# A change to a kernel

A Trainium2 kernel in raw Bass. Each change is traced through the code before it is run; then its result is given, and at the end why.

## The inputs

From the reference program:

~~~python
D_MODEL = 1024
BATCH = 1
SEQ = 128
DEPTH = 2
DEC_BATCH = 1
DEC_SEQ = 256
PAST_LEN = 128
GRID_W = 64
N_ATTN_LAYERS = (DEPTH + 1) // 2
N_HYENA_LAYERS = DEPTH // 2
MLA_HEADS = 8
Q_RANK = 384
KV_RANK = 128
NOPE_DIM = 64
ROPE_DIM = 32
V_DIM = 64
QK_DIM = NOPE_DIM + ROPE_DIM
ROPE_THETA = 10000.0
NA_HEADS = 8
NA_HEAD_DIM = 64
NA_KH = 8
NA_KW = 16
NA_KBW = 2 * NA_KW
NA_WIDTH = NA_HEADS * NA_HEAD_DIM
ATTN_IN = Q_RANK + KV_RANK + ROPE_DIM + 3 * NA_WIDTH
ATTN_OUT = MLA_HEADS * V_DIM + NA_WIDTH
Q_BLOCK = 128
HY_ORDER = 2
HY_BANDS = 8
HY_EMB = 1 + 2 * HY_BANDS
HY_FF = 64
HY_SHORT = 3
HY_TARGET = 1e-2
HY_FAST_DECAY = 0.3
HY_SLOW_DECAY = 1.5
HY_MOD_SHIFT = 0.05
N_GROUPS = 4
EXPERTS_PER_GROUP = 8
N_EXPERTS = N_GROUPS * EXPERTS_PER_GROUP
TOP_K = 2
D_EXPERT = 256
EPS = 1e-6
NEG_INF = -1e30
kernel_name = 'hybrid_mla_natten_hyena_hmoe_step'
~~~

The reference program's inputs, by name, type and shape:

~~~text
x_prompt: float32 [1, 128, 1024]
x_sample: float32 [1, 256, 1024]
cache_mla_ckv: float32 [1, 1, 128, 128]
cache_mla_krope: float32 [1, 1, 128, 32]
cache_na_k: float32 [1, 1, 128, 8, 64]
cache_na_v: float32 [1, 1, 128, 8, 64]
c: float32 [1, 1024]
c_ctx: float32 [1024]
ada_w: float32 [2, 1024, 6144]
ada_b: float32 [2, 6144]
norm_mix: float32 [2, 1024]
norm_ffn: float32 [2, 1024]
attn_w_in: float32 [1, 1024, 2080]
mla_q_norm: float32 [1, 384]
mla_kv_norm: float32 [1, 128]
mla_w_q_up: float32 [1, 384, 768]
mla_w_kv_up: float32 [1, 128, 1024]
mla_q_gain: float32 [1, 96]
mla_k_gain: float32 [1, 96]
na_q_gain: float32 [1, 64]
na_k_gain: float32 [1, 64]
na_rpb: float32 [1, 8, 15, 31]
attn_w_out: float32 [1, 1024, 1024]
hy_w_in: float32 [1, 1024, 3072]
hy_b_in: float32 [1, 3072]
hy_conv_w: float32 [1, 3, 3072]
hy_conv_b: float32 [1, 3072]
hy_filt_w1: float32 [1, 17, 64]
hy_filt_b1: float32 [1, 64]
hy_filt_freq: float32 [1, 2, 64]
hy_filt_w2: float32 [1, 64, 64]
hy_filt_b2: float32 [1, 64]
hy_filt_w3: float32 [1, 64, 4096]
hy_skip: float32 [1, 2, 1024]
hy_w_out: float32 [1, 1024, 1024]
moe_w_group: float32 [2, 1024, 4]
moe_b_group: float32 [2, 4]
moe_w_router: float32 [2, 1024, 32]
moe_b_router: float32 [2, 32]
moe_w_gate: float32 [2, 32, 1024, 256]
moe_w_up: float32 [2, 32, 1024, 256]
moe_w_down: float32 [2, 32, 256, 1024]
~~~

## The kernel

This version passes the check below. Parts that the changes do not touch are left out, as marked.

~~~python
import math
from contextlib import ExitStack
import numpy as np
import concourse.bass as bass
from concourse import mybir
F32 = mybir.dt.float32
I32 = mybir.dt.int32
ALU = mybir.AluOpType
ACT = mybir.ActivationFunctionType
AX = mybir.AxisListType.X
P = 128
D = 1024
KC = D // P
SEQ, DEC = 128, 256
T = (SEQ + DEC) // P
NTOK = T * P
PAST = 128
NH = 8
QR, KVR, NOPE, ROPE, VD = 384, 128, 64, 32, 64
QK = NOPE + ROPE
NAD = 64
NAW = NH * NAD
WIN0 = QR + KVR + ROPE
GRID_W, ROWS = 64, DEC // 64
# ... lines 25 to 27 left out
NG, EPG = 4, 8
NE = NG * EPG
# ... lines 30 to 36 left out
MSLOT = 4608
ESLOT = 6144
RING = 0
RW = RING + 3 * MSLOT
# ... lines 41 to 43 left out
MODO = HTO + T * D
WORK = MODO + 6 * D
# ... lines 46 to 50 left out
MROWO = CTO + 256
# ... lines 52 to 104 left out
class Signal:
    def __init__(self, sem):
        self.sem, self.count = sem, 0
    def by(self, ins, i):
        assert i == self.count, (i, self.count)
        self.count += 1
        ins.then_inc(self.sem, 1)
    def at(self, eng, i):
        eng.wait_ge(self.sem, i + 1)
# ... lines 114 to 116 left out
    def by(self, ins, i):
        self.whole.by(ins, i * self.step + self.offset)
    def at(self, eng, i):
        self.whole.at(eng, i * self.step + self.offset)
class Chain:
    def __init__(self, eng, sem):
        self.eng, self.sem, self.n = eng, sem, 0
    def __call__(self, ins):
        self.n += 1
        ins.then_inc(self.sem, 1)
        self.eng.wait_ge(self.sem, self.n)
def build(nc, a, stage=99):
    ctx = ExitStack()
    with ctx:
        sb = ctx.enter_context(nc.sbuf_tensor("arena", [P, TOTAL], F32))
        ps = ctx.enter_context(nc.psum_tensor("banks", [P, 8, 512], F32))
        mod_d = nc.dram_tensor("mod_rows", (2, 2, 6 * D), F32).ap()
        names = {}
        def sig(name):
            if name not in names:
                names[name] = Signal(ctx.enter_context(nc.semaphore(name)))
            return names[name]
# ... lines 139 to 147 left out
        def sem(name):
            return ctx.enter_context(nc.semaphore(name))
        def v(off, *dims):
            n = int(np.prod(dims))
            ap = sb[:, off:off + n]
            if len(dims) == 2:
                return ap.rearrange("p (a b) -> p a b", a=dims[0])
            if len(dims) == 3:
                return ap.rearrange("p (a b c) -> p a b c", a=dims[0], b=dims[1])
            if len(dims) == 4:
                return ap.rearrange("p (a b c d) -> p a b c d", a=dims[0], b=dims[1], c=dims[2])
            return ap
        def bc(ap, n, at=1):
# ... lines 161 to 171 left out
        ident, upper, ones = tab[:, 0:128], tab[:, 128:256], tab[:, 256:384]
# ... lines 173 to 177 left out
        mrow = v(MROWO, 6, P)
# ... lines 179 to 183 left out
        negmax, rsum = st[:, 88:96], st[:, 96:104]
# ... lines 185 to 191 left out
        def item(n, *dims):
            return v(RING + (n % 3) * MSLOT, *dims)
        def expert(s):
            o = RING + s * ESLOT
            gu = v(o, 2, KC, DE)
            return gu, v(o + 2 * KC * DE, 2, D)
        QT, KT = v(WORK, NH, NTOK), v(WORK + 3072, NH, NTOK + PAST)
        NQT, NKT = v(WORK + 7168, 4, NTOK), v(WORK + 8704, 4, NTOK + PAST)
        V = v(MODO, 4, D)
        bias = v(RW, 2, NH, ROWS, GRID_W)
# ... lines 202 to 209 stand in the diff
        qg, kg = v(RW + 10368, QK), v(RW + 10464, QK)
        lat = v(HO, 3, WIN0)
        cin = v(HO + 3 * WIN0, KVR + ROPE)
        sq = v(HO + 1792, 768)
        rt = v(HO + 2560, 2, NH, 32)
# ... lines 215 to 222 stand in the diff
        number = {k: n for n, k in enumerate(items)}
        ndma = {"ada": 2, "up": 2, "w3": 3}
        loads = [0, 0, 0]
        landed = {}
        for n, k in enumerate(items):
# ... lines 228 to 233 left out
        down_free = [sem(f"down_free{i}") for i in range(4)]
# ... lines 235 to 244 left out
        place, owner, turn = {}, [None] * 8, [0]
        def open_(pe, kind, i, freed_by, bank=None):
            b = turn[0] % 8 if bank is None else bank
            turn[0] += 1
            for name, j in owner[b] or ():
                sig(name).at(pe, j)
            owner[b] = freed_by
            place[kind, i] = b
            return ps[:, b, :]
        def close(mm, kind, i):
            sig("psum_" + kind).by(mm, i)
        def read(eng, kind, i):
            sig("psum_" + kind).at(eng, i)
            return ps[:, place[kind, i], :]
        units = ([("nq", t) for t in range(3)] + [("nk", t) for t in range(3)]
# ... lines 260 to 262 left out
        for kind, t in units[:6] + [("nv", t) for t in range(3)] + units[6:]:
# ... lines 264 to 266 left out
        n = 0
        for kind, t in units + [("ck", 3)]:
# ... lines 269 to 280 stand in the diff
        def router_off():
            return WORK + 6400
        def steps_of(eng, e):
            return (eng.value_load(tbi[0:1, bass.ds(e, 1)], min_val=1, max_val=MAXPER),
                    eng.value_load(tbi[0:1, bass.ds(e + NE, 1)], min_val=0, max_val=MAXSTEPS))
# ... lines 286 to 339 left out
        def _(pe):
            def mm(out, lhsT, rhs, start=True, stop=True):
                return pe.matmul(out, lhsT, rhs, start=start, stop=stop, skip_group_check=True)
            def arrived(k):
                pe.wait_ge(item_loaded[number[k] % 3], landed[k])
                return number[k]
            def used(ins, k):
                sig("item_used").by(ins, number[k])
            def ada(l, n, bank=None):
# ... lines 349 to 366 stand in the diff
                    sig(name).at(pe, i)
            def scaled_transposes(u):
                for t in range(T):
                    sig("xdiag").at(pe, u // 2 * 3 + t)
                    for j in range(2):
                        i = (u * 3 + t) * 2 + j
                        o = open_(pe, "hT", i, [evicted(u, t, j)], 2 + t * 2 + j if u == 0 else None)
                        for k in range(4):
                            c = slice((4 * j + k) * P, (4 * j + k + 1) * P)
                            last = mm(o[:, k * P:(k + 1) * P], x[:, t, c], xdiag[:, t, :])
                        close(last, "hT", i)
            def transposes(u, tiles=range(T)):
                for t in tiles:
                    sig("h").at(pe, u // 2 * 3 + t)
                    for j in range(2):
                        i = (u * 3 + t) * 2 + j
                        o = open_(pe, "hT", i, [evicted(u, t, j)])
                        for k in range(4):
                            last = pe.transpose(o[:, k * P:(k + 1) * P], h[:, t, 4 * j + k, :], ident)
# ... lines 386 to 396 left out
            def attention():
# ... lines 398 to 429 left out
                def turn_unit(kind, t):
# ... lines 431 to 437 left out
                    for j in range(2 if kind in "qk" else 1):
                        i = uT[kind, t, j]
                        o = open_(pe, "uT", i, [("uT", i)])
                        for b in range(4):
                            if kind in "qk":
                                hd = 4 * j + b
# ... lines 444 to 447 left out
                def turn_latents(t):
                    o = open_(pe, "latT", t, [("latT", t)])
                    if t < T:
                        sig("lat").at(pe, t)
                        for c in range(4):
                            last = pe.transpose(o[:, c * P:(c + 1) * P], lat[:, t, c * P:(c + 1) * P], ident)
                    else:
                        last = pe.transpose(o[:, 3 * P:4 * P], cin[:, 0:KVR], ident)
                    close(last, "latT", t)
                produce("nq", 0)
                for n, (kind, t) in enumerate(units):
                    if n + 1 < len(units):
                        if units[n + 1] == ("q", 0):
# ... lines 461 to 465 left out
                        produce(*units[n + 1])
                    if n in at_unit:
                        ada(*at_unit[n])
# ... lines 469 to 515 stand in the diff
                pe.wait_ge(route_loaded, 80 * (l + 1))
                for t in range(T):
                    transposes(u, (t,))
                    hT_ready(u, t)
                    for k in range(KC):
                        last = mm(o_logit[:, t * 36:(t + 1) * 36], hT[:, k, t * P:(t + 1) * P], WR[:, k, :], k == 0, k == KC - 1)
                close(last, "logit", l)
                sig("choice").at(pe, l)
                both = v(WORK + 6832 + 480, T, NE)
                o = open_(pe, "rank", l, [("pos", l)])
                for t in range(T):
                    for s in range(t + 1):
                        last = mm(o[:, t * NE:(t + 1) * NE], upper if s == t else ones, both[:, s, :], s == 0, s == t)
                close(last, "rank", l)
                o = open_(pe, "count", l, [("count", l)])
                for t in range(T):
                    last = mm(o[0:NE, 0:P], both[:, t, :], ones, t == 0, t == T - 1)
                close(last, "count", l)
# ... lines 534 to 607 left out
                def four_experts(r, first):
                    n, b = steps_of(pe, r * 4)
                    for s in range(4):
                        pe.wait_ge(gu_loaded[s], (r + 1) * 32 + l * 32 * (NE // 4))
# ... lines 612 to 623 left out
                        pe.wait_ge(down_loaded[s], (r + 1) * 16 + l * 16 * (NE // 4))
# ... lines 625 to 784 left out
            o = open_(pe, "gains", 0, [("gains", 0)], 0)
            close(pe.transpose(o[:, 0:16], gain_rows[0:16, :], ident[0:16, 0:16]), "gains", 0)
            ada(0, 0, 1)
            scaled_transposes(0)
            for n in range(1, 4):
                ada(0, n, (n + 1) % 2)
                turn_row(0, n - 1)
# ... lines 792 to 798 stand in the diff
                moe(0)
            if stage >= 3:
# ... lines 801 to 806 left out
        @block.vector
        def _(dve):
# ... lines 809 to 818 stand in the diff
                        dve.wait_ge(mod_stored[0 if n < 6 else 1 if n < 10 else 2], 64 * (l + 1))
                sig("ada_row").by(dve.tensor_copy(mrow[:, m % 6, :], o[:, 0:P]), m)
            def scales(u):
                dve.wait_ge(gain_loaded, 16 * (u // 2 + 1))
                dve.wait_ge(sb_loaded, 32 * (u // 2 + 1))
                for g in range(2):
                    link(dve.scalar_tensor_tensor(mod[:, g, 1, :], mod[:, g, 1, :], 1.0, gain, ALU.add, ALU.mult))
            def norm(u, t):
                sig("rstd").at(dve, u * 3 + t)
                g = min(t, 1)
                ht = h[:, t].rearrange("p k q -> p (k q)")
                link(dve.scalar_tensor_tensor(ht, x[:, t, :], rstd[:, t:t + 1], mod[:, g, 1, :], ALU.mult, ALU.mult))
                sig("h").by(tt(ht, ht, mod[:, g, 0, :], ALU.add), u // 2 * 3 + t)
            def columns(l, n):
                o = read(dve, "colT", l * 4 + n)[:, 0:P].rearrange("p (g r) -> p g r", g=4)[:, :, 0:2]
                k = slice(n % 2 * 4, n % 2 * 4 + 4)
                if n < 2:
                    ins = dve.tensor_copy(shift[:, k, :], o)
                else:
                    ins = dve.scalar_tensor_tensor(slope[:, k, :], o, 1.0, bc(gains[:, l, k], 2, 2), ALU.add, ALU.mult)
                sig("colT").by(ins, l * 4 + n)
            def scaled(u, t):
                sig("rstd").at(dve, u * 3 + t)
                sig("xdiag").by(dve.tensor_scalar(xdiag[:, t, :], ident, rstd[:, t:t + 1], None, ALU.mult), u // 2 * 3 + t)
            def modulated(u, t):
                sig("colT").at(dve, u // 2 * 4 + 3)
                o = read(dve, "hT", (u * 3 + t) * 2 + 1)
                g = min(t, 1)
                for k in range(4, KC):
                    ins = dve.tensor_scalar(hT[:, k, t * P:(t + 1) * P], o[:, (k - 4) * P:(k - 3) * P], slope[:, k, g:g + 1],
                                            shift[:, k, g:g + 1], ALU.mult, ALU.add)
                sig("hTd").by(ins, u // 2 * 3 + t)
            def residual(l):
                dve.wait_ge(gate_loaded, 32 * (2 * l + 1))
                for j in range(2):
                    for t in range(T):
# ... lines 855 to 858 left out
                        sig("xmix").by(tt(x[:, t, c], x[:, t, c], tmp[:, i % 2, :], ALU.add), i)
# ... lines 860 to 862 left out
            def attention():
# ... lines 864 to 869 left out
                    sig("lat").by(dve.tensor_copy(lat[:, t, QR + KVR:WIN0], kv[:, KVR:KVR + ROPE]), t)
# ... lines 871 to 877 stand in the diff
                    red = dve.tensor_reduce(hms[:, b, :], sq[:, 0:NH * w].rearrange("p (h w) -> p h w", h=NH), AX, ALU.add)
                    if kind == "k":
                        link(red)
                        red = dve.tensor_scalar(hms[:, b, :], hms[:, b, :], lat_ms[:, t, 2:3], None, ALU.add)
                    sig("hms").by(red, n)
                    sig("hrs").at(dve, n)
                    if n >= 2:
                        pk, pt = units[n - 2]
# ... lines 886 to 889 left out
                    if kind in ("nq", "nk"):
                        o = read(dve, "proj", proj[kind, t, 0])
                        dv = d[:, 0:NAW].rearrange("p (h w) -> p h w", h=NH)
                        link(tt(dv, o.rearrange("p (h w) -> p h w", h=NH), bc(hrs[:, b, :], NAD, 2), ALU.mult))
                        sig("normed").by(tt(dv, dv, bc(nqg if kind == "nq" else nkg, NH, 1), ALU.mult), n)
                        continue
                    dv = d.rearrange("p (h w) -> p h w", h=NH)
                    if kind == "k":
                        sig("vout").at(dve, t)
                    for j in range(2):
                        o = read(dve, "proj", proj[kind, t, j])
                        hs = slice(4 * j, 4 * j + 4)
                        if kind == "q":
                            ins = tt(dv[:, hs, :], o[:, 0:384].rearrange("p (h w) -> p h w", h=4), bc(hrs[:, b, hs], QK, 2), ALU.mult)
                        else:
                            ins = tt(dv[:, hs, 0:NOPE], o.rearrange("p (h w) -> p h w", h=4)[:, :, 0:NOPE], bc(hrs[:, b, hs], NOPE, 2), ALU.mult)
                    if kind == "k":
                        kr = lat[:, t, QR + KVR:WIN0] if t < T else cin[:, KVR:KVR + ROPE]
                        ins = tt(dv[:, :, NOPE:QK], bc(kr, NH, 1), bc(hrs[:, b, :], ROPE, 2), ALU.mult)
                    link(ins)
                    ins = tt(dv, dv, bc(qg if kind == "q" else kg, NH, 1), ALU.mult)
                    if t in (1, 2):
                        link(ins)
                        r = dv[:, :, NOPE:QK]
                        o = 480 + (t - 1) * 64
                        cos, sin = tab[:, o:o + 32], tab[:, o + 32:o + 64]
                        tt(rt[:, 0], r, bc(cos, NH, 1), ALU.mult)
                        for half in range(2):
# ... lines 918 to 920 left out
                            ins = tt(dst, src, bc(sn, NH, 1), ALU.mult)
# ... lines 922 to 952 stand in the diff
                dve.wait_ge(route_loaded, 80 * (l + 1))
                ov = o[:, 0:108].rearrange("p (t c) -> p t c", t=T)
                ins = tt(logit, ov, bc(brt, T, 1), ALU.add)
# ... lines 956 to 963 left out
                big = [v(WORK + 6832 + 48 + 96 * i, T, NE) for i in range(4)]
                EL, oh1, oh2, kb = big
                link(dve.reduce_max(gm, G, AX))
# ... lines 967 to 970 left out
                link(dve.reduce_max(km, key, AX))
# ... lines 972 to 1044 left out
                with dve.Fori(0, NE) as e:
                    n, b = steps_of(dve, e)
                    with dve.Fori(0, n) as j:
# ... lines 1048 to 1051 left out
                        dve.tensor_scalar(e1, ex, 1.0, None, ALU.add).then_inc(s_["moe_dve"], 1)
                        dve.wait_ge(s_["moe_dve"], g * 4 + 2)
                        dve.reciprocal(e2, e1).then_inc(s_["moe_dve"], 1)
# ... lines 1055 to 1059 left out
                        tt(share, parts[:, 0, :], parts[:, 1, :], ALU.add).then_inc(s_["moe_share"], 1)
# ... lines 1061 to 1213 left out
            sig("cexp").at(dve, 0)
            link(dve.tensor_scalar(ce, ce, 1.0, None, ALU.add))
# ... lines 1216 to 1227 stand in the diff
                modulated(0, t)
            if stage >= 1:
# ... lines 1230 to 1242 left out
        def _(act):
# ... lines 1244 to 1258 left out
            def hT_out(u):
                if u % 2 == 0:
                    sig("colT").at(act, u // 2 * 4 + 3)
                for t in range(T):
                    if u % 2 == 0:
                        o = read(act, "hT", (u * 3 + t) * 2)
                        g = min(t, 1)
                        for k in range(4):
                            ins = act.activation(hT[:, k, t * P:(t + 1) * P], o[:, k * P:(k + 1) * P], ACT.Identity,
                                                 bias=shift[:, k, g:g + 1], scale=slope[:, k, g:g + 1])
# ... lines 1269 to 1274 left out
            def attention():
                for t in range(T):
# ... lines 1277 to 1281 left out
                    sig("lat_ms").by(act.activation(sq[:, 512:512 + ROPE], kv[:, KVR:KVR + ROPE], ACT.Square, scale=QK ** -0.5,
                                                    accum_out=lat_ms[:, t, 2:3]), t)
# ... lines 1284 to 1308 left out
                def turned(kind, t):
                    for j in range(2 if kind in "qk" else 1):
# ... lines 1311 to 1315 left out
                        else:
                            dst = (NQT if kind == "nq" else NKT)[:, :, ts_]
                        sig("uT").by(act.activation(dst, o, ACT.Copy), i)
                square_unit(0)
                for n, (kind, t) in enumerate(units):
                    if n + 1 < len(units):
                        if units[n + 1] == ("q", 0):
                            for tt_ in range(T):
                                o = read(act, "proj", proj["nv", tt_, 0])
                                sig("nv").by(act.activation(V[:, tt_, NAW:], o, ACT.Copy), tt_)
                            for tt_ in range(4):
                                o = read(act, "latT", tt_).rearrange("p (c t) -> p c t", c=4)
                                c0 = 0 if tt_ < T else 3
                                sig("latT").by(act.activation(LT[:, c0:4, tt_ * P:(tt_ + 1) * P], o[:, c0:4, :], ACT.Copy), tt_)
# ... lines 1330 to 1333 left out
                turned("ck", 3)
                sig("lat").at(act, 0)
# ... lines 1336 to 1365 stand in the diff
                act.activation(sc[:, 24:36], sc[:, 24:36], ACT.Exp)
                sig("choice").at(act, l)
                sig("gexp").by(act.activation(sc[:, 20:23], sc[:, 20:23], ACT.Exp), l)
                for k in range(KC):
                    o = read(act, "xs", (l * KC + k) * 2)
                    sig("xs_a").by(act.activation(XS[:, k, 0:512], o, ACT.Copy), l * KC + k)
                for r in range(2):
                    sig("wr").by(act.activation(wr[:, r, :], read(act, "rows", l * 4 + 2 + r)[:, 0:NTOK], ACT.Copy), l * 2 + r)
                pg, pt = (ps[:, place[n, l], :] for n in ("pg", "pt"))
# ... lines 1375 to 1379 left out
                def rows_out(g, last_of):
                    act.wait_ge(s_["moe_py"], g)
                    if last_of is not None:
                        act.sem_inc(down_free[last_of], 1)
                    act.wait_ge(s_["moe_move"], g + 1)
                    act.activation(ysb, py, ACT.Copy).then_inc(s_["moe_y"], 1)
                def gates(g):
                    act.wait_ge(s_["moe_pg"], g + 2)
                    act.activation(gsb.rearrange("p i q f -> p (i q f)"), pg, ACT.Copy).then_inc(s_["moe_g"], 1)
                def sigmoid(g):
                    act.wait_ge(s_["moe_pt"], g + 1)
                    act.activation(ex, pt[:, 0:2 * M].rearrange("p (f m) -> p f m", f=2), ACT.Exp, scale=-1.0).then_inc(s_["moe_e"], 1)
# ... lines 1392 to 1412 left out
                act.activation(ex, ex, ACT.Copy).then_inc(sig("moe_end").sem, 1)
# ... lines 1414 to 1509 left out
        def _(pool):
# ... lines 1511 to 1541 left out
            def hyena():
                for b in range(4):
# ... lines 1544 to 1547 left out
                    if b == 0:
                        pool.wait_ge(item_loaded[number[("w3",)] % 3], landed[("w3",)])
# ... lines 1550 to 1560 left out
            if stage >= 1:
                pool.dma_start(V[:, 3, NAW:], a["cache_na_v"].rearrange("b a t h d -> (b a t) (h d)")).then_inc(in_ctxv, 16)
                sig("psum_hT").at(pool, 5)
                for dst, nme in ((cin[:, 0:KVR], "cache_mla_ckv"), (cin[:, KVR:], "cache_mla_krope")):
                    pool.dma_start(dst, a[nme].rearrange("b a t c -> (b a t) c")).then_inc(in_ctx, 16)
                pool.dma_start(cnk, a["cache_na_k"].rearrange("b a t h d -> (b a t) (h d)")).then_inc(in_ctx, 16)
# ... lines 1567 to 1575 stand in the diff
                    link(pool.affine_select(out=b[:, :, 0:48], in_=b[:, :, 0:48], compare_op=ALU.is_ge, fill=NEG,
                                            base=8, pattern=[[0, 64], [1, 48]], channel_multiplier=-1))
# ... lines 1578 to 1583 stand in the diff
            if stage >= 3:
                rms(2)
# ... lines 1586 to 1590 left out
        def _(sp):
            def load(k):
                n = number[k]
# ... lines 1594 to 1596 left out
                if k[0] == "ada":
                    _, l, c = k
                    sp.dma_start(item(n, KC, 512), a["ada_w"][l].rearrange("(p k) n -> p k n", k=KC)[:, :, c * 512:(c + 1) * 512]).then_inc(s, 16)
                    o = RING + (n % 3) * MSLOT + 4096
                    sp.dma_start(sb[0:1, o:o + 512], a["ada_b"][l:l + 1, c * 512:(c + 1) * 512]).then_inc(s, 16)
                elif k[0] == "win":
                    c0, w = (0, WIN0) if k[1] == 0 else (WIN0 + NAW * (k[1] - 1), NAW)
                    sp.dma_start(item(n, KC, w), a["attn_w_in"][0].rearrange("(p k) n -> p k n", k=KC)[:, :, c0:c0 + w]).then_inc(s, 16)
                elif k[0] == "up":
                    sp.dma_start(item(n, 3, NH * QK), a["mla_w_q_up"][0].rearrange("(c p) n -> p c n", p=P)).then_inc(s, 16)
                    sp.dma_start(v(RING + (n % 3) * MSLOT + 2304, NH * 2 * NOPE), a["mla_w_kv_up"][0]).then_inc(s, 16)
# ... lines 1608 to 1612 left out
                elif k[0] == "w3":
                    for dr in range(2):
                        sp.dma_start(W3[dr * FF:(dr + 1) * FF, :], a["hy_filt_w3"][0, :, dr * 2 * D:(dr + 1) * 2 * D]).then_inc(s, 16)
# ... lines 1616 to 1622 stand in the diff
                    sig("psum_proj").at(eng, proj[("nq", "nk", "nv")[k[1] - 1], T - 1, 0])
                elif k[0] == "up":
                    sig("psum_proj").at(eng, proj["k", 3, 1])
                elif k[0] in ("out", "hyout"):
                    sig("psum_out").at(eng, (6 if k[0] == "hyout" else 0) + k[1] * 3 + 2)
                elif k[0] == "hyin":
                    sig("psum_hp").at(eng, k[1] * 4 + 3)
                elif k[0] == "w3":
# ... lines 1631 to 1637 stand in the diff
                    sp.dma_start(dst[g, :, c0:c0 + n, :], mrow[32 * g:32 * g + 2, m0 % 6:m0 % 6 + n, :]).then_inc(mod_stored[j], 16)
            def load_mod(l):
# ... lines 1640 to 1647 left out
            def load_experts(l):
                def one(s, e, uses):
# ... lines 1650 to 1655 left out
                    if uses is not None:
                        sp.wait_ge(down_free[s], uses)
# ... lines 1658 to 1664 left out
            def load_router(l):
# ... lines 1666 to 1668 left out
                sp.dma_start(brt[:, NG:36], rows(a["moe_b_router"], l * NE, NE)).then_inc(route_loaded, 16)
# ... lines 1670 to 1673 left out
            if stage >= 1:
# ... lines 1675 to 1678 left out
                sp.dma_start(bias.rearrange("p a b c d -> p (a b c d)"), a["bias"]).then_inc(in_bias, 16)
                groups = {(l, n): (l, j) for l in range(2) for j, n in enumerate((5, 9, 11))}
                for k in items0[9:]:
                    load(k)
                    n = number[k] - 2
                    if items[n][0] == "ada" and items[n][1:] in groups:
                        store_mod(*groups[items[n][1:]])
# ... lines 1686 to 1692 stand in the diff
                sig("xmix").at(sp, 5)
                load_experts(0)
                load_gate(0, 1)
            if stage >= 3:
# ... lines 1697 to 1699 left out
                for half in range(2):
                    sp.dma_start(w2[0:FF, half * FF:(half + 1) * FF], a["hy_filt_w2"][0]).then_inc(in_hy, 16)
# ... lines 1702 to 1709 stand in the diff
                    sp.dma_start(hrow[24 * c:24 * c + 24, :], a[nme].rearrange("o (c p) -> (o c) p", p=P)).then_inc(in_rows, 16)
                for tap in range(3):
# ... lines 1712 to 1718 left out
                for k in items1[3:6]:
                    load(k)
                load(items1[6])
                load(items1[7])
                load(items1[8])
# ... lines 1724 to 1758 left out
    arrays.update(in_tab=table(), in_dft=dft_table(), in_zt=zt, in_win=win)
# ... lines 1760 to 1764 left out
~~~

## The check

Each version is built for the chip and then run in the instruction-level simulator with its race detector on. The run must end, and the outputs must be finite and agree with the reference within bounds. A version can fail by a data race, a semaphore race, a deadlock, NaN or inf, wrong values, a read of memory that it has not written, or a refusal by the build. The simulator fills memory that was never written with NaN and refuses most reads of bytes that still belong to an earlier tile.

## Change 1, to the kernel above

~~~diff
--- before.py
+++ after.py
@@ -202,8 +202,8 @@
         LT = v(RW + 4096, 4, NTOK + PAST)
         NB = v(RW + 6144, 2, NH * QK)
         cnk = v(RW + 7680, NAW)
-        PB = v(RW + 8192, 2, 3, P)
-        PTS = v(RW + 8960, 2, 3, P)
+        PB = [v(RW + 8192, 2, 3, P), v(RW + 6144, 2, 3, P)]
+        PTS = [v(RW + 8960, 2, 3, P), v(RW + 6912, 2, 3, P)]
         tmp = v(RW + 8192, 2, 512)
         qn, kvn = v(RW + 9728, QR), v(RW + 10112, KVR)
         nqg, nkg = v(RW + 10240, NAD), v(RW + 10304, NAD)
@@ -215,8 +215,10 @@
         OT = hT
         gain = v(WORK + 10176, D)
         junk = v(WORK + D, D)
+        chunks = [(l, n) for l in range(2) for n in range(4, 12)] + [(1, n) for n in range(4)]
+        turn_of = {c: i for i, c in enumerate([(0, n) for n in range(4)] + chunks)}
         items0 = ([("ada", 0, n) for n in range(4)] + [("win", i) for i in range(4)] + [("up",)]
-                  + [("ada", 0, n) for n in range(4, 12)] + [("ada", 1, n) for n in range(12)]
+                  + [("ada", l, n) for l, n in chunks]
                   + [("out", 0), ("out", 1)])
         items1 = [("hyin", i) for i in range(6)] + [("w3",), ("hyout", 0), ("hyout", 1)]
         items = items0 + items1
@@ -269,12 +271,10 @@
             for j in range(2 if kind in "qk" else 1):
                 uT[kind, t, j] = n
                 n += 1
-        chunks = [(0, n) for n in range(4, 12)] + [(1, n) for n in range(12)]
         at_unit = {7: chunks[0], 9: chunks[1]}
-        at_head = {int(2.6 * n) + 1: c for n, c in enumerate(chunks[2:])}
-        sub0 = [(1, n) for n in range(4)]
-        heads = [(kind, t, hd) for kind in range(2) for t in range(T) for hd in range(NH)]
-        NU = len(heads)
+        at_pair = {int(1.32 * n) + 1: c for n, c in enumerate(chunks[2:])}
+        pairs = [(kind, t, hd) for kind in range(2) for t in range(T) for hd in range(0, NH, 2)]
+        NU = len(pairs)
         MLA_SCALE = QK ** -0.5
         def nkeys(t):
             return 1 if t == 0 else 3
@@ -349,18 +349,18 @@
                 i = arrived(("ada", l, n))
                 w = item(i, KC, 512)
                 brow = v(RING + (i % 3) * MSLOT + 4096, 512)
-                o = open_(pe, "ada", l * 12 + n, [("ada_row", l * 12 + n)], bank)
+                o = open_(pe, "ada", turn_of[l, n], [("ada_row", turn_of[l, n])], bank)
                 for k in range(KC):
                     for g in range(4):
                         mm(o[32 * g:32 * g + 32, 0:P], cT[:, k, :], w[:, k, g * P:(g + 1) * P], k == 0, False)
                 for g in range(4):
                     last = mm(o[32 * g:32 * g + 32, 0:P], ones[0:1, 0:32], brow[0:1, g * P:(g + 1) * P], False, True)
-                close(last, "ada", l * 12 + n)
+                close(last, "ada", turn_of[l, n])
             def turn_row(l, n):
-                sig("ada_row").at(pe, l * 12 + n)
+                sig("ada_row").at(pe, turn_of[l, n])
                 i = l * 4 + n
                 o = open_(pe, "colT", i, [("colT", i)], i % 2 if l == 0 else None)
-                close(pe.transpose(o[:, 0:P], mrow[:, (l * 12 + n) % 6, :], ident), "colT", i)
+                close(pe.transpose(o[:, 0:P], mrow[:, turn_of[l, n] % 6, :], ident), "colT", i)
             def hT_ready(u, t):
                 for j in range(2):
                     name, i = evicted(u, t, j)
@@ -469,47 +469,49 @@
                     turn_unit(kind, t)
                 turn_unit("ck", 3)
                 def scores(i):
-                    kind, t, hd = heads[i]
+                    kind, t, hd = pairs[i]
                     if i == 0:
                         sig("uT").at(pe, uT["ck", 3, 0])
                         pe.wait_ge(in_ctxv, 16)
-                    o = open_(pe, "S", i, [("expd", i)])
                     k0, k1 = (0, P) if t == 0 else (P, NTOK + PAST)
-                    if kind == 0:
-                        q, k = QT[0:QK, hd, t * P:(t + 1) * P], KT[0:QK, hd, k0:k1]
-                    else:
-                        r = 64 * (hd % 2)
-                        q, k = NQT[r:r + 64, hd // 2, t * P:(t + 1) * P], NKT[r:r + 64, hd // 2, k0:k1]
-                    close(mm(o[:, 0:k1 - k0], q, k), "S", i)
+                    for r in range(2):
+                        o = open_(pe, "S", 2 * i + r, [("expd", i)], 2 * (i % 2) + r)
+                        if kind == 0:
+                            q, k = QT[0:QK, hd + r, t * P:(t + 1) * P], KT[0:QK, hd + r, k0:k1]
+                        else:
+                            q, k = (m[64 * r:64 * r + 64, hd // 2] for m in (NQT, NKT))
+                            q, k = q[:, t * P:(t + 1) * P], k[:, k0:k1]
+                        last = mm(o[:, 0:k1 - k0], q, k)
+                    sig("psum_S").by(last, i)
                 def turn_probs(i):
-                    o = open_(pe, "PT", i, [("PT", i)])
                     sig("prob").at(pe, i)
-                    for b in range(nkeys(heads[i][1])):
-                        last = pe.transpose(o[:, b * P:(b + 1) * P], PB[:, i % 2, b, :], ident)
-                    close(last, "PT", i)
+                    for r in range(2):
+                        o = open_(pe, "PT", 2 * i + r, [("PT", i)], 4 + r)
+                        for b in range(nkeys(pairs[i][1])):
+                            last = pe.transpose(o[:, b * P:(b + 1) * P], PB[i % 2][:, r, b, :], ident)
+                    sig("psum_PT").by(last, i)
                 def values(i):
-                    kind, t, hd = heads[i]
-                    if hd % 2 == 0:
-                        open_(pe, "O", i // 2, [("OT", i // 2)])
-                    o = ps[:, place["O", i // 2], :]
+                    kind, t, hd = pairs[i]
+                    o = open_(pe, "O", i, [("OT", i)], 6)
                     sig("PT").at(pe, i)
                     n = nkeys(t)
-                    r = 64 * (hd % 2)
                     for b in range(n):
-                        last = mm(o[r:r + 64, 0:P], V[:, 0 if t == 0 else 1 + b, kind * 512 + hd * 64:kind * 512 + hd * 64 + 64],
-                                  PTS[:, i % 2, b, :], b == 0, b == n - 1)
+                        for r in range(2):
+                            last = mm(o[64 * r:64 * r + 64, 0:P],
+                                      V[:, 0 if t == 0 else 1 + b, kind * 512 + (hd + r) * 64:kind * 512 + (hd + r) * 64 + 64],
+                                      PTS[i % 2][:, r, b, :], b == 0, b == n - 1)
                     sig("pv").by(last, i)
-                for i in range(NU + 2):
+                for i in range(NU + 3):
                     if i < NU:
                         scores(i)
-                    if 1 <= i <= NU:
-                        turn_probs(i - 1)
-                    if i >= 2:
-                        values(i - 2)
-                    if i in at_head:
-                        ada(*at_head[i])
-                    if i - 1 in at_head and at_head[i - 1] in sub0:
-                        turn_row(*at_head[i - 1])
+                    if 2 <= i <= NU + 1:
+                        turn_probs(i - 2)
+                    if i >= 3:
+                        values(i - 3)
+                    if i in at_pair:
+                        ada(*at_pair[i], 7)
+                for n in range(4):
+                    turn_row(1, n)
             def moe(l):
                 u = 2 * l + 1
                 o_logit = open_(pe, "logit", l, [("logit", l)])
@@ -792,7 +794,7 @@
             turn_row(0, 3)
             if stage >= 1:
                 attention()
-                sig("OT").at(pe, NU // 2 - 1)
+                sig("OT").at(pe, NU - 1)
                 for i in range(6):
                     out_part(0, "out", i, 0, KC)
             if stage >= 2:
@@ -809,10 +811,11 @@
             link = Chain(dve, sem("dve_chain"))
             def tt(o, p, q, op):
                 return dve.tensor_tensor(o, p, q, op)
-            def ada_row(m):
+            def ada_row(c):
+                m = turn_of[c]
                 o = read(dve, "ada", m)
                 if m >= 6:
-                    l, n = (m - 6) // 12, (m - 6) % 12
+                    l, n = list(turn_of)[m - 6]
                     if n < 4:
                         sig("psum_colT").at(dve, l * 4 + n)
                     else:
@@ -871,7 +874,7 @@
                 for n, (kind, t) in enumerate(units):
                     if n - 1 in at_unit:
                         l, c = at_unit[n - 1]
-                        ada_row(l * 12 + c)
+                        ada_row((l, c))
                     b = n % 2
                     sig("sq").at(dve, n)
                     w = NOPE if kind != "q" else QK
@@ -922,31 +925,33 @@
                         link(ins)
                         ins = tt(r, rt[:, 0], rt[:, 1], ALU.add)
                     sig("normed").by(ins, n)
-                for i in range(NU + 2):
-                    if 1 <= i <= NU:
-                        j = i - 1
-                        n = nkeys(heads[j][1])
-                        sig("expd").at(dve, j)
-                        c = rsum[:, j % 8:j % 8 + 1]
-                        link(dve.reciprocal(c, c))
-                        pb = PB[:, j % 2, 0:n, :]
-                        sig("prob").by(dve.tensor_scalar(pb, pb, c, None, ALU.mult), j)
+                for i in range(NU + 1):
                     if i < NU:
-                        kind, t, hd = heads[i]
+                        kind, t, hd = pairs[i]
                         n = P if t == 0 else 3 * P
-                        o = read(dve, "S", i)
+                        sig("psum_S").at(dve, i)
+                        o = ps[:, 2 * (i % 2):2 * (i % 2) + 2, :]
                         if kind == 1 and t > 0:
                             if hd == 0:
                                 sig("bias").at(dve, 1)
-                            link(tt(o[:, 0:DEC], o[:, 0:DEC], bias[:, t - 1, hd].rearrange("p r c -> p (r c)"), ALU.add))
-                        c = negmax[:, i % 8:i % 8 + 1]
-                        link(dve.reduce_max(c, o[:, 0:n], AX))
+                            link(tt(o[:, :, 0:DEC], o[:, :, 0:DEC], bias[:, t - 1, hd:hd + 2].rearrange("p h r c -> p h (r c)"), ALU.add))
+                        c = negmax[:, 2 * (i % 4):2 * (i % 4) + 2]
+                        link(dve.reduce_max(c, o[:, :, 0:n], AX))
                         sig("negmax").by(dve.tensor_scalar(c, c, -(MLA_SCALE if kind == 0 else 1.0), None, ALU.mult), i)
-                    if i in at_head:
-                        l, n = at_head[i]
-                        ada_row(l * 12 + n)
-                    if i - 1 in at_head and at_head[i - 1] in sub0:
-                        columns(*at_head[i - 1])
+                    if i >= 1:
+                        j = i - 1
+                        n = nkeys(pairs[j][1])
+                        sig("expd").at(dve, j)
+                        c = rsum[:, 2 * (j % 4):2 * (j % 4) + 2]
+                        link(dve.reciprocal(c, c))
+                        for r in range(2):
+                            pb = PB[j % 2][:, r, 0:n, :]
+                            ins = dve.tensor_scalar(pb, pb, c[:, r:r + 1], None, ALU.mult)
+                        sig("prob").by(ins, j)
+                    if i in at_pair:
+                        ada_row(at_pair[i])
+                for n in range(4):
+                    columns(1, n)
             def moe(l):
                 both = v(WORK + 6832 + 480, T, NE)
                 o = read(dve, "logit", l)
@@ -1216,12 +1221,12 @@
             link(dve.reciprocal(ce, ce))
             sig("cT").by(tt(cT[:, :, 0:2].rearrange("p k r -> p r k"), cv_, ce, ALU.mult), 0)
             sig("gains").by(dve.tensor_copy(gains.rearrange("p l k -> p (l k)"), read(dve, "gains", 0)[:, 0:16]), 0)
-            ada_row(0)
+            ada_row((0, 0))
             for t in range(T):
                 scaled(0, t)
             sig("gains").at(dve, 0)
             for n in range(1, 4):
-                ada_row(n)
+                ada_row((0, n))
                 columns(0, n - 1)
             columns(0, 3)
             for t in range(T):
@@ -1336,30 +1341,31 @@
                 store(a["new_mla_ckv"].rearrange("b a t c -> (b a t) c"), lat[:, 0, QR:QR + KVR])
                 store(a["new_mla_krope"].rearrange("b a t c -> (b a t) c"), lat[:, 0, QR + KVR:WIN0])
                 store(a["new_na_v"].rearrange("b a t h d -> (b a t) (h d)"), V[:, 0, NAW:])
-                for i in range(NU + 2):
-                    if 1 <= i <= NU:
-                        j = i - 1
-                        n = nkeys(heads[j][1])
-                        o = read(act, "PT", j)
-                        if j >= 2:
-                            sig("pv").at(act, j - 2)
-                        sig("PT").by(act.activation(PTS[:, j % 2, 0:n, :], o[:, 0:n * P].rearrange("p (b k) -> p b k", b=n), ACT.Copy), j)
+                for i in range(NU + 3):
                     if i < NU:
-                        kind, t, hd = heads[i]
+                        kind, t, hd = pairs[i]
                         n = nkeys(t)
                         sig("negmax").at(act, i)
                         if i >= 2:
                             sig("psum_PT").at(act, i - 2)
-                        o = read(act, "S", i)
-                        sig("expd").by(act.activation(PB[:, i % 2, 0:n, :].rearrange("p b k -> p (b k)"), o[:, 0:n * P], ACT.Exp,
-                                                      bias=negmax[:, i % 8:i % 8 + 1], scale=MLA_SCALE if kind == 0 else 1.0,
-                                                      accum_out=rsum[:, i % 8:i % 8 + 1]), i)
-                    if i >= 2 and i % 2 == 1:
+                        for r in range(2):
+                            c = 2 * (i % 4) + r
+                            ins = act.activation(PB[i % 2][:, r, 0:n, :].rearrange("p b k -> p (b k)"), ps[:, 2 * (i % 2) + r, 0:n * P], ACT.Exp,
+                                                 bias=negmax[:, c:c + 1], scale=MLA_SCALE if kind == 0 else 1.0, accum_out=rsum[:, c:c + 1])
+                        sig("expd").by(ins, i)
+                    if 2 <= i <= NU + 1:
                         j = i - 2
-                        kind, t, hd = heads[j]
+                        n = nkeys(pairs[j][1])
+                        sig("psum_PT").at(act, j)
+                        if j >= 2:
+                            sig("pv").at(act, j - 2)
+                        o = ps[:, 4:6, 0:n * P].rearrange("p r (b k) -> p r b k", b=n)
+                        sig("PT").by(act.activation(PTS[j % 2][:, :, 0:n, :], o, ACT.Copy), j)
+                    if i >= 3:
+                        j = i - 3
+                        kind, t, hd = pairs[j]
                         sig("pv").at(act, j)
-                        sig("OT").by(act.activation(OT[:, kind * 4 + hd // 2, t * P:(t + 1) * P],
-                                                    ps[:, place["O", j // 2], 0:P], ACT.Copy), j // 2)
+                        sig("OT").by(act.activation(OT[:, kind * 4 + hd // 2, t * P:(t + 1) * P], ps[:, 6, 0:P], ACT.Copy), j)
             def moe(l):
                 sc = v(WORK + 6832, 48)
                 sig("gx").at(act, l)
@@ -1567,9 +1573,11 @@
                 for t in range(T):
                     sig("lat_ms").at(pool, t)
                     power(lat_rs[:, t, 0:2], lat_ms[:, t, 0:2], 2, "lat_rs", t)
-                for n in range(len(units)):
+                def unit_power(n):
                     sig("hms").at(pool, n)
                     power(hrs[:, n % 2, :], hms[:, n % 2, :], 8, "hrs", n)
+                for n in range(6):
+                    unit_power(n)
                 pool.wait_ge(in_bias, 16)
                 for hf in range(2):
                     b = bias[64 * hf:64 * hf + 64].rearrange("p a b c d -> p (a b c) d")
@@ -1578,6 +1586,8 @@
                     sig("bias").by(pool.affine_select(out=b[:, :, 16:64], in_=b[:, :, 16:64], compare_op=ALU.is_ge, fill=NEG,
                                                       base=-9, pattern=[[0, 64], [-1, 48]], channel_multiplier=1), hf)
                     sig("bias").at(pool, hf)
+                for n in range(6, len(units)):
+                    unit_power(n)
             if stage >= 2:
                 rms(1)
                 moe(0)
@@ -1616,7 +1626,7 @@
                     sp.dma_start(skip_row[0:1, :], a["hy_skip"].rearrange("o r d -> o (r d)")).then_inc(s, 16)
             def wait_used(eng, k):
                 if k[0] == "ada":
-                    sig("psum_ada").at(eng, k[1] * 12 + k[2])
+                    sig("psum_ada").at(eng, turn_of[k[1], k[2]])
                 elif k == ("win", 0):
                     sig("psum_kvr").at(eng, T - 1)
                 elif k[0] == "win":
@@ -1631,7 +1641,7 @@
                     sig("skip").at(eng, 7)
             def store_mod(l, j):
                 c0, n = ((4, 2), (6, 4), (10, 2))[j]
-                m0 = l * 12 + c0
+                m0 = turn_of[l, c0]
                 sig("ada_row").at(sp, m0 + n - 1)
                 dst = mod_d[l].rearrange("r (c g x) -> g r c x", c=12, g=4)
                 for g in range(4):
@@ -1686,7 +1696,7 @@
                         if items[n][1:] == (0, 5):
                             load_gate(0, 0)
             if stage >= 2:
-                sig("OT").at(sp, NU // 2 - 1)
+                sig("OT").at(sp, NU - 1)
                 sp.wait_ge(out_sem, 64)
                 load_mod(0)
                 load_router(0)
@@ -1702,8 +1712,10 @@
                 for i, src in enumerate((a["hy_filt_b1"][0], a["hy_filt_freq"][0, 0], a["hy_filt_b2"][0], a["hy_filt_freq"][0, 1])):
                     for half in range(1 if i < 2 else 2):
                         sp.dma_start(fcol[half * FF:(half + 1) * FF, i:i + 1], src.rearrange("(p o) -> p o", o=1)).then_inc(in_hy, 16)
-                for i, k in enumerate(items1[:3]):
-                    sp.wait_ge(down_free[i], NE // 4)
+                for k in items1[:3]:
+                    o = number[k] % 3 * MSLOT
+                    for s in range(o // ESLOT, (o + MSLOT - 1) // ESLOT + 1):
+                        sp.wait_ge(down_free[s], NE // 4)
                     load(k)
                 sp.wait_ge(down_free[3], NE // 4)
                 for c, (nme, n) in enumerate((("hy_b_in", 24), ("hy_conv_b", 24))):
~~~

### Trace

1. Hunks, in order.
- `PB`, `PTS` become lists; parity 0 stays at RW+8192 and RW+8960, parity 1 sits at RW+6144 and RW+6912, the words of `NB`.
- `chunks` becomes (0,4..11), (1,4..11), (1,0..3); `turn_of` renumbers ada; `items0` follows.
- `at_pair`, `pairs`, `NU` = 24.
- PE `ada`, `turn_row` use `turn_of`.
- PE attention: S in banks 0-3, PT in 4-5, O in 6, ada in 7; `turn_row(1, n)` after the loop.
- `OT` waits become `NU - 1`.
- DVE `ada_row(c)`; DVE loop by pairs; `columns(1, n)` after it.
- ACT loop by pairs.
- Pool: bias masking moves between units 5 and 6.
- SP: `wait_used`, `store_mod`, `down_free` waits.

2. Numbering. `turn_of`: (0,0..11) is 0..11, (1,4..11) is 12..19, (1,0..3) is 20..23. `chunks[2:]` has 18 entries; `int(1.32*n)+1` gives 1,2,3,4,6,7,8,10,11,12,14,15,16,18,19,20,22,23, all distinct and inside both loops (DVE runs to i=24). `psum_ada` and `ada_row` counts rise in order, so the `Signal.by` assertion holds.

3. `mrow` slots. `store_mod`: l=0 gives m0 = 4, 6, 10, slots 4:6, 0:4, 4:6. l=1 gives m0 = 12, 14, 18, slots 0:2, 2:6, 0:2; none wraps past 6. Does `ada_row` overwrite an unread slot? m=6..9 wait `psum_colT` 0..3. m=10,11 wait `mod_stored[0]` ≥ 64; m=12..15 `mod_stored[1]` ≥ 64; m=16,17 `mod_stored[2]` ≥ 64; m=18,19 wait for (1,4),(1,5), `mod_stored[0]` ≥ 128; m=20..23 wait for (1,6..9), `mod_stored[1]` ≥ 128. m=18,19 (slots 0,1) are overwritten by nobody; m=20..23 hold slots 2..5 until `turn_row(1, n)`. Every slot is covered.

4. Can those stores be issued? `items0[9:]` starts at number 9; (0,4) is 9, (1,9) is 22, (1,11) is 24. The store for item n follows `load` of n+2, which reuses the slot of n-1, already consumed. `store_mod(1,1)` waits for `ada_row` 17, then m=20 proceeds; its item (number 25) is loaded after 24. No cycle. Can the l=1 store on `mod_stored[0]` mix with the l=0 wait at 64? It follows `ada_row` 13, later on DVE than the waits of m=10,11. For `mod_stored[1]`, the second store needs row 17, after m=15's wait; `mod_stored[2]` needs row 19, after m=17's. Each threshold has one meaning.

5. S banks. `scores(i)` opens banks 2(i%2)+r freed by `("expd", i)`; `scores(i+2)` waits on it. `expd` is attached to the second Exp, after both reads on ACT's in-order queue. ACT dropped `read(act, "S", i)` but waits `negmax` i, which DVE raises after `psum_S` i and its linked `reduce_max`. For kind 1 the two matmuls come from row tiles 0 and 64 with no wait between them and land in different banks; the Trainium skill, PSUM — Partial Sum Buffer, says that different row tiles cannot access the same bank at the same time. `psum_S` on the last matmul covers both, since matmuls complete in program order. The bias add has one PSUM input, shape [128,2,256], fp32: legal.

6. `negmax`, `rsum`: columns 2(i%4)..+2 of 8. DVE rewrites `negmax` at i+4 after waiting `expd` i+2 in trip i+3. ACT rewrites `rsum` at i+4 after `psum_PT` i+2, which follows `prob` i+2. Both reuses are ordered.

7. Aliasing of `PB[1]`, `PTS[1]` on `NB` (6144..7680: 768+768 words, ending at `cnk`). First write of `PB[1]` is ACT's Exp at i=1. `NB` was written by DVE and read by PE's `turn_unit` transposes. ACT has waited `psum_uT` for each in `turned`, and `scores(0)` waits `uT` of "ck", the last index. So every read precedes the write. The stores ACT issues read `lat` and `V`; lines 1330 to 1333 and 886 to 889 are left out, so any DMA out of `NB` cannot be seen. `PB[0]`, `PTS[0]` cover the same words as before.

8. PB and PTS turns. Exp i writes `PB[i%2]` after `psum_PT` i-2; the DVE scaling of i-2 precedes that through `prob`. DVE scales both heads after `expd` j and the linked reciprocal, on disjoint slices; `prob` rides on the second. `PTS[j%2]` is written after `pv` j-2. Banks 4,5: `turn_probs(j)` opens bank 4 waiting `("PT", j-1)`, then bank 5 on the same; each bank's owner is set separately, so no self-wait arises.

9. Cycle test. PE trip i: `scores(i)` needs `expd` i-2; `turn_probs(i-2)` needs `prob` i-2 and `PT` i-3; `values(i-3)` needs `OT` i-4, `PT` i-3. ACT trip i: Exp i needs `psum_PT` i-2, made in PE trip i; `PT` i-3 was copied in ACT trip i-1, `OT` i-4 likewise. DVE trip i-1 needs `psum_S` i-1 and `expd` i-2 to raise `prob` i-2. ACT's `OT` i-3 needs `pv` i-3 from PE trip i. `ada` in bank 7 at trip i waits for the prior `ada_row`, an earlier DVE trip; DVE's `ada_row` at trip i needs PE trip i, whose needs come from DVE trips before it, and `expd` i-1 from ACT trip i-1. Last trips: PE i=26 does `values(23)`, ACT i=26 raises `OT` 23. Acyclic.

10. Bank 6 accumulation. Two groups are interleaved: b=0 has start on partitions 0-63, then start on 64-127. The same PSUM page states that a start clears bits only on the quadrants written and that groups in different quadrants are independent; `ada` interleaves four such groups. Sums are right. Head hd+r goes to rows 64r of `OT[:, kind*4 + hd//2]`, as before.

11. First use of fixed banks: `open_` waits on `owner[b]` left by uT and proj, all raised before the ACT and DVE loops. `turn_row(1, n)` rotates with `bank=None` and waits on `expd`, `PT`, `OT` or `ada_row` owners, all reached. `columns(1, n)` overwrites `shift`, `slope`, whose layer-0 readers finished long before; `colT` indices 4..7 follow 3.

12. Pool. Masking now runs after `unit_power(5)` and waits `in_bias`. Is that DMA blocked by later units? SP issues it before `items0[9:]`; `load("up")` waits for slot of item 5, `proj["nq", 2]`. Lines 1675 to 1678 are left out; the printed waits name only projections of the first units. `hrs` 6 onward merely comes later, and `bias` is still awaited by DVE at `hd == 0`.

13. `down_free`. `items1[:3]` are numbers 31, 32, 33: slots 1, 2, 0. Words 4608..9215 give s=0,1; 9216..13823 give s=1,2; 0..4607 gives s=0. All indices are below 4 and cover the overlapped expert slots.

14. Weighing. No printed line yields a race, cycle or wrong index. The riskiest new access is the Exp write into `PB[1]` over `NB`, closed by `sig("uT").at(pe, uT["ck", 3, 0])` ahead of `psum_S` and `negmax`. The forecast is a pass.

Verdict before the run: it passes the check (chance of passing: 80 in 100).

### Result

The version passed the check. It also gave the right result on a Trainium2 chip.

## Why change 1 passed

A near version failed with a data race:

~~~text
PsumBankConflict: PSUM bank conflict (core 0): PE WRITE(banks) and the earlier DVE READ(banks) both use PSUM bank 7, partitions 0-31, and nothing orders them: the earlier instruction is DVE instruction #165 and engine PE is only synchronized with DVE instructions through #164.
Prior Instruction I-5428 : DVE TensorCopy wait:S[psum_colT]>=5 out=[dt.float32@arena_set+53040:[[53184, 128], [1, 8]]] in=[dt.float32@banks_set+3712:[[4096, 128], [32, 4], [1, 2]]]  update:S[colT]++1
[cut]
~~~

From that version to this one (the hunks that bear on the fault; 6 others are left out):

~~~diff
--- before.py
+++ after.py
@@ -216,6 +216,8 @@
         gain = v(WORK + 10176, D)
         junk = v(WORK + D, D)
+        chunks = [(l, n) for l in range(2) for n in range(4, 12)] + [(1, n) for n in range(4)]
+        turn_of = {c: i for i, c in enumerate([(0, n) for n in range(4)] + chunks)}
         items0 = ([("ada", 0, n) for n in range(4)] + [("win", i) for i in range(4)] + [("up",)]
-                  + [("ada", 0, n) for n in range(4, 12)] + [("ada", 1, n) for n in range(12)]
+                  + [("ada", l, n) for l, n in chunks]
                   + [("out", 0), ("out", 1)])
         items1 = [("hyin", i) for i in range(6)] + [("w3",), ("hyout", 0), ("hyout", 1)]
@@ -270,8 +272,6 @@
                 uT[kind, t, j] = n
                 n += 1
-        chunks = [(0, n) for n in range(4, 12)] + [(1, n) for n in range(12)]
         at_unit = {7: chunks[0], 9: chunks[1]}
         at_pair = {int(1.32 * n) + 1: c for n, c in enumerate(chunks[2:])}
-        sub0 = [(1, n) for n in range(4)]
         pairs = [(kind, t, hd) for kind in range(2) for t in range(T) for hd in range(0, NH, 2)]
         NU = len(pairs)
@@ -356,15 +356,10 @@
                 for g in range(4):
                     last = mm(o[32 * g:32 * g + 32, 0:P], ones[0:1, 0:32], brow[0:1, g * P:(g + 1) * P], False, True)
-                close(last, "ada", l * 12 + n)
+                close(last, "ada", turn_of[l, n])
             def turn_row(l, n):
-                sig("ada_row").at(pe, l * 12 + n)
+                sig("ada_row").at(pe, turn_of[l, n])
                 i = l * 4 + n
-                if l == 0:
-                    o = open_(pe, "colT", i, [("colT", i)], i % 2)
-                else:
-                    place["colT", i] = 7
-                    sig("colT").at(pe, i - 1)
-                    o = ps[:, 7, P:2 * P]
-                close(pe.transpose(o[:, 0:P], mrow[:, (l * 12 + n) % 6, :], ident), "colT", i)
+                o = open_(pe, "colT", i, [("colT", i)], i % 2 if l == 0 else None)
+                close(pe.transpose(o[:, 0:P], mrow[:, turn_of[l, n] % 6, :], ident), "colT", i)
             def hT_ready(u, t):
                 for j in range(2):
@@ -516,6 +511,6 @@
                     if i in at_pair:
                         ada(*at_pair[i], 7)
-                    if i - 1 in at_pair and at_pair[i - 1] in sub0:
-                        turn_row(*at_pair[i - 1])
+                for n in range(4):
+                    turn_row(1, n)
             def moe(l):
                 u = 2 * l + 1
@@ -838,5 +834,5 @@
                 sig("h").by(tt(ht, ht, mod[:, g, 0, :], ALU.add), u // 2 * 3 + t)
             def columns(l, n):
-                o = read(dve, "colT", l * 4 + n)[:, l * P:(l + 1) * P].rearrange("p (g r) -> p g r", g=4)[:, :, 0:2]
+                o = read(dve, "colT", l * 4 + n)[:, 0:P].rearrange("p (g r) -> p g r", g=4)[:, :, 0:2]
                 k = slice(n % 2 * 4, n % 2 * 4 + 4)
                 if n < 2:
@@ -954,8 +950,7 @@
                         sig("prob").by(ins, j)
                     if i in at_pair:
-                        l, n = at_pair[i]
-                        ada_row(l * 12 + n)
-                    if i - 1 in at_pair and at_pair[i - 1] in sub0:
-                        columns(*at_pair[i - 1])
+                        ada_row(at_pair[i])
+                for n in range(4):
+                    columns(1, n)
             def moe(l):
                 both = v(WORK + 6832 + 480, T, NE)
~~~

The weak place is PSUM bank 7, which `ada(*at_pair[i], 7)` rewrites on 18 trips. The code's rule is that `open_` waits only on what `owner[b]` records. The Trainium skill, PSUM — Partial Sum Buffer, requires two engines to be kept apart by bank and quadrant, even on disjoint columns.

The near version broke this rule. Its `turn_row` for layer 1 took `o = ps[:, 7, P:2 * P]` without `open_`, so `owner[7]` never named `colT`. The message's I-5428 waits `psum_colT>=5` and reads at 3712 = 7·512+128, so it is `columns(1, 0)`. Chunk (1,0) sat at trip 8, so that read ran in DVE trip 9.

The PE write is not named. It is likely the first matmul of `ada(1, 1)` in trip 10, on `o[0:32]`. That matmul had waited on `ada_row` 12 and on `prob` 8, likely #164, the instruction just before the read.

In this version the only reader of bank 7 inside the loop is `ada_row`, which each `ada` records as owner. `chunks` puts (1,0..3) last, so their rows stay in `mrow` slots 2..5. `turn_row(1, n)` runs after the loop through `open_(pe, "colT", i, [("colT", i)], ...)`, as in the kernel before the change, so later writers of that bank wait on `colT`. The near version on a chip: not run.

The trace in hindsight. Steps 9 and 11 decided it: `ada` in bank 7 waits on the prior `ada_row`, and `turn_row(1, n)` goes through `open_` after the loop. Step 14 named `PB[1]` over `NB` as the riskiest access, while the near version's run points at bank 7.

Step 7 rested on left-out lines for the readers of `NB` and the `psum_uT` wait in `turned`. Step 12 rested on left-out lines for the wait of `load("up")`. Step 11 cited no line for "finished long before". The pass with the race detector on settles these three doubts, and the chip run gave the right result.

To carry over. When a change pins work to fixed PSUM banks, list every DVE or ACT access to each bank and check that the next PE write is ordered after each of them, directly or through other waits, as `expd` covers `reduce_max` through `negmax` here. A write that bypasses the kernel's owner record leaves its reader unguarded, even on disjoint columns, unless another wait covers that read.
